# A change to a kernel

A Trainium2 kernel in Tile. Each change is traced through the code before it is run; then its result is given, and at the end why.

## The inputs

From the reference program:

~~~python
D_MODEL = 2048
BATCH = 1
SEQ = 512
DEPTH = 1
D_MIX = D_MODEL
CHUNK = 128
SGU_GROUPS = 8
SGU_DIM = (D_MIX // 2) // SGU_GROUPS
SGU_WIDTH = SGU_GROUPS * SGU_DIM
HEAD_DIM = 64
N_Q_HEADS = (D_MIX // 2) // HEAD_DIM
N_KV_HEADS = 2
WINDOW = 128
ATTN_WIDTH = N_Q_HEADS * HEAD_DIM
KV_WIDTH = N_KV_HEADS * HEAD_DIM
IN_WIDTH = 2 * SGU_WIDTH + ATTN_WIDTH + 2 * KV_WIDTH
PEER_HEADS = 8
N_KEYS = 128
N_EXPERTS = N_KEYS * N_KEYS
PEER_TOPK = 16
D_QUERY = 256
EXPERT_BLOCK = 128
EPS = 1e-6
kernel_name = "hybrid_gmlp_swa_sink_peer_block"
_first_inputs = setup_inputs
_narrow_inputs = setup_inputs
_drawn_inputs = setup_inputs
def setup_inputs(seed: int = 0) -> dict:
    key = jax.random.key(seed)
    ks = jax.random.split(key, 16)
    L = DEPTH
    def nrm(k, shape, scale):
        return jax.random.normal(k, shape, jnp.float32) * scale
    return {
        "x": nrm(ks[0], (BATCH, SEQ, D_MODEL), 1.0),
        "norm1_g": 1.0 + nrm(ks[1], (L, D_MODEL), 0.01),
        "w_in": nrm(ks[2], (L, D_MODEL, IN_WIDTH), D_MODEL ** -0.5),
        "sgu_ln_g": 1.0 + nrm(ks[3], (L, SGU_GROUPS, SGU_DIM), 0.01),
        "sgu_ln_b": nrm(ks[4], (L, SGU_GROUPS, SGU_DIM), 0.01),
        "w_spatial": nrm(ks[5], (L, SGU_GROUPS, CHUNK, CHUNK), CHUNK ** -0.5),
        "b_spatial": 1.0 + nrm(ks[6], (L, SGU_GROUPS, CHUNK), 0.01),
        "attn_sinks": nrm(ks[7], (L, N_Q_HEADS), 0.5),
        "w_out": nrm(ks[8], (L, D_MIX, D_MODEL), D_MIX ** -0.5),
        "norm2_g": 1.0 + nrm(ks[9], (L, D_MODEL), 0.01),
        "w_query": nrm(ks[10], (L, D_MODEL, PEER_HEADS * D_QUERY), D_MODEL ** -0.5),
        "sub_keys": nrm(ks[11], (L, 2, N_KEYS, D_QUERY // 2), (D_QUERY // 2) ** -0.5),
        "expert_down": nrm(ks[12], (L, N_EXPERTS, D_MODEL), D_MODEL ** -0.5),
        "expert_up": nrm(ks[13], (L, N_EXPERTS, D_MODEL), PEER_HEADS ** -0.5),
        "norm_f_g": 1.0 + nrm(ks[14], (D_MODEL,), 0.01),
    }
def setup_inputs(seed=0):
    import zlib
    import numpy as np
    out = dict(_first_inputs(seed))
    spreads = {}
    factors = {}
    for name, (base, spread) in spreads.items():
        noise = np.random.default_rng([zlib.crc32(name.encode()), seed]).standard_normal(out[name].shape)
        drawn = base * np.exp(spread * noise) if base else spread * noise
        out[name] = __import__('jax').numpy.asarray(drawn.astype(out[name].dtype))
    for name, factor in factors.items():
        out[name] = (out[name] * factor).astype(out[name].dtype)
    return out
def setup_inputs(seed=0):
    out = dict(_narrow_inputs(seed))
    wider = {'norm1_g': 4.32,
     'sgu_ln_g': 7.29,
     'sgu_ln_b': 7.58,
     'b_spatial': 5.83,
     'attn_sinks': 11.51,
     'norm2_g': 3.79,
     'norm_f_g': 6.27}
    for name, times in wider.items():
        mean = out[name].mean()
        out[name] = (mean + times * (out[name] - mean)).astype(out[name].dtype)
    return out
def setup_inputs(seed=0):
    import zlib
    import numpy as np
    out = dict(_drawn_inputs(seed))
    spreads = {}
    factors = {}
    for name, (base, spread) in spreads.items():
        noise = np.random.default_rng([zlib.crc32(name.encode()), seed]).standard_normal(out[name].shape)
        drawn = base * np.exp(spread * noise) if base else spread * noise
        out[name] = __import__('jax').numpy.asarray(drawn.astype(out[name].dtype))
    for name, factor in factors.items():
        out[name] = (out[name] * factor).astype(out[name].dtype)
    return out
~~~

## The kernel

This version passes the check below. Parts that the changes do not touch are left out, as marked.

~~~python
from collections import deque
from contextlib import ExitStack
import concourse.bass as bass
import concourse.tile as tile
from concourse import mybir
from concourse.masks import make_identity
from concourse._compat import with_exitstack
F32 = mybir.dt.float32
F32R = mybir.dt.float32r
BF16 = mybir.dt.bfloat16
I32 = mybir.dt.int32
U32 = mybir.dt.uint32
AF = mybir.ActivationFunctionType
OP = mybir.AluOpType
AX = mybir.AxisListType
PSUM = bass.MemoryType.PSUM
DRAM = bass.MemoryType.DRAM
P = 128
D = 2048
T = 512
NB = T // P
KT = D // P
# ... lines 23 to 25 left out
PH = 8
TOPK = 16
NK = 128
EPS = 1e-6
ND = 3
TD = ND * P
GB = ND
# ... lines 33 to 38 stand in the diff
class Filler:
    def __init__(self):
# ... lines 41 to 46 stand in the diff
    def tick(self, budget, pace=0.0):
        later, self.later = self.later, []
        for f in later:
# ... lines 50 to 61 stand in the diff
                self.credit -= 1.0
                self.paced.popleft()()
    def drain(self):
        while self.q or self.later:
            self.tick(1e9)
        while self.paced:
            self.paced.popleft()()
class Stream:
    LOAD, SPLIT = 2, 2
# ... lines 71 to 76 stand in the diff
            i = self.loaded
            self.raw[i] = self.pool.tile([P, 2048], F32, name="wraw", bufs=2)
            self.nc.sync.dma_start(self.raw[i], self.chunks[i])
            self.loaded += 1
    def make(self, n):
        while self.split < min(n, 2 * len(self.chunks)):
            p = self.split
            self.load(p // 2 + 1)
            src = self.raw[p // 2][:, (p % 2) * 1024:(p % 2 + 1) * 1024]
# ... lines 86 to 92 stand in the diff
                del self.raw[p // 2]
                self.load(p // 2 + 1 + self.LOAD)
    def get(self, p):
        self.make(p + 1 + self.SPLIT)
        return self.parts.pop(p)
@with_exitstack
def block_kernel(ctx, tc, a, out):
    nc = tc.nc
    ctx.enter_context(tc.manual_schedule())
    def mm3(ps, w, x, start, stop):
        (wh, wl), (xh, xl) = w, x
        nc.tensor.matmul(ps, wh, xh, start=start, stop=False)
        nc.tensor.matmul(ps, wh, xl, start=False, stop=False)
        nc.tensor.matmul(ps, wl, xh, start=False, stop=stop)
    def bcast(ap, n):
        return bass.AP(tensor=ap.tensor, offset=ap.offset, ap=[[0, P], [1, n]])
    const = ctx.enter_context(tc.tile_pool(name="const", bufs=1))
    wpool = ctx.enter_context(tc.tile_pool(name="wpool", bufs=2))
    dram = ctx.enter_context(tc.tile_pool(name="dram", bufs=1, space=DRAM))
    a_dram = dram.tile([NPRE, P, TD], F32, name="a_dram")
    g_dram = dram.tile([NTG, P, NK * TG], F32, name="g_dram")
    order = []
    done = 0
    for c in range(NCHUNK):
        need = min(NK, max(NPRE, CB * (c + 1) + 1))
        while done < need:
            order.append(("d", done))
            done += 1
        order.append(("u", c))
    chunks = [a["win"][i] for i in range(26)]
    chunks += [a["wout"][i] for i in range(16)]
    chunks += [a["wq"][i] for i in range(16)]
    for kind, i in order:
        if kind == "d":
            chunks.append(a["down"][i])
# ... lines 128 to 133 stand in the diff
    x_rows = a["x"].rearrange("(b p) d -> b p d", p=P)
    xs = []
    for b in range(NB):
        xt = pin.tile([P, D], F32, name=f"xt{b}")
        nc.sync.dma_start(xt, x_rows[b])
        xs.append(xt)
        if b == 0:
            gbc = pin.tile([P, D], F32, name="gbc")
            nc.scalar.dma_start(gbc, bcast(a["norm1_g"], D))
    W.load(2)
    ident = const.tile([P, P], F32, name="ident")
    make_identity(nc, ident)
# ... lines 146 to 150 left out
    half = const.tile([P, 32], F32, name="half")
    nc.gpsimd.memset(half, -0.5)
    subk = const.tile([P, 2, NK], F32, name="subk")
    nc.scalar.dma_start(subk, a["subk"].rearrange("i p k -> p i k"))
    def rstd_of(pool, sums, n, scale):
        v = pool.tile([P, n], F32, name="var")
        nc.vector.tensor_scalar(v, sums, scale, EPS, op0=OP.mult, op1=OP.add)
        r = pool.tile([P, n], F32, name="rstd", bufs=4)
        nc.gpsimd.tensor_tensor(r, v, half[:, :n], op=OP.pow)
        return r
    def to_columns(src, pairs, pool, tag, col):
        hi, lo = pairs
        for q in range(4):
            ps = pool.tile([P, 4, P], F32, name=tag)
            for j in range(4):
                k = 4 * q + j
                nc.tensor.transpose(ps[:, j, :], src[:, k * P:(k + 1) * P], ident)
            h = hi[:, 4 * q:4 * q + 4, col:col + P]
            nc.scalar.copy(h, ps)
            nc.vector.tensor_sub(lo[:, 4 * q:4 * q + 4, col:col + P], ps, h.bitcast(F32))
    ps1 = tc.alloc_tile_pool(name="ps1", bufs=1, space=PSUM, reuse_waits="tile")
    acc_tile = lambda: ps1.tile([P, 512], F32, name="acc", bufs=5)
    tr_tile = lambda: ps1.tile([P, 512], F32, name="tr", bufs=3)
    pmix = tc.alloc_tile_pool(name="pmix", bufs=1, side="right")
    uT = pmix.tile([P, GROUPS, T], F32, name="uT")
    qT = pmix.tile([P, GROUPS, T], F32, name="qT")
    phT = tc.alloc_tile_pool(name="phT", bufs=1, side="right")
    hT = [phT.tile([P, KT, T], F32R, name=f"hT{i}") for i in range(2)]
    class Tr:
        def tile(self, shape, dt, name):
# ... lines 181 to 191 stand in the diff
    vT = pa.tile([P, T], F32, name="vT")
    va = pa.tile([P, NB, P], F32, name="va")
    vg = pa.tile([P, NB, GROUPS * P], F32, name="vg")
    lng = pa.tile([P, GROUPS * P], F32, name="lng")
# ... lines 196 to 200 left out
    nc.scalar.dma_start(sink, bcast(a["sinks"], HEADS))
    nc.scalar.dma_start(lng, bcast(a["ln_g"], GROUPS * P))
    nc.scalar.dma_start(lnb, bcast(a["ln_b"], GROUPS * P))
    nc.scalar.dma_start(bsb.rearrange("p g t -> p (g t)"), bcast(a["b_s"], GROUPS * P))
    for g in range(GROUPS):
        nc.gpsimd.affine_select(out=wsT[:, g, :], in_=wsT[:, g, :], pattern=[[1, P]],
                                compare_op=OP.is_ge, fill=0.0, base=0, channel_multiplier=-1)
    mask = pa.tile([P, 2 * P], F32, name="mask")
    nc.gpsimd.memset(mask, 0.0)
    nc.gpsimd.affine_select(out=mask, in_=mask, pattern=[[1, 2 * P]], compare_op=OP.is_ge,
                            fill=-BIG, base=-1, channel_multiplier=-1)
    nc.gpsimd.affine_select(out=mask, in_=mask, pattern=[[-1, 2 * P]], compare_op=OP.is_ge,
                            fill=-BIG, base=P, channel_multiplier=1)
    def column_tile(evac):
        nonlocal piece
        ps = acc_tile()
        for h in range(2):
            hi, lo = W.get(piece)
            piece += 1
            for k in range(8):
                kt = 8 * h + k
                mm3(ps, (hi[:, k * P:(k + 1) * P], lo[:, k * P:(k + 1) * P]),
                    (hT[0][:, kt, :], hT[1][:, kt, :]), kt == 0, kt == KT - 1)
            if h == 1:
                evac(ps)
            fill.tick(2.5)
    column_tile(lambda ps: nc.scalar.copy(kT, ps))
    column_tile(lambda ps: nc.scalar.copy(vT, ps))
    def v_rows():
        t = tr_tile()
        for b in range(NB):
            nc.tensor.transpose(t[:, b * P:(b + 1) * P], vT[:, b * P:(b + 1) * P], ident)
        nc.scalar.copy(va.rearrange("p b d -> p (b d)"), t)
    fill.add(0.0, v_rows)
    for i in range(8):
        column_tile(lambda ps, i=i: nc.scalar.copy(qT[:, i, :], ps))
    def attention(b):
# ... lines 238 to 240 left out
        def heads(hf):
            rows = slice(hf * HD, (hf + 1) * HD)
# ... lines 243 to 246 left out
            def scores():
                for hp in range(4):
# ... lines 249 to 254 left out
                    nc.vector.scalar_tensor_tensor(
                        s[:, 2 * hp:2 * hp + 2, :w],
                        ps[:, :2 * w].rearrange("p (j k) -> p j k", j=2), HD ** -0.5,
                        mask[:, None, 2 * P - w:].to_broadcast([P, 2, w]),
                        op0=OP.mult, op1=OP.add)
                nc.vector.tensor_reduce(mx, s[:, :, :w], axis=AX.X, op=OP.max)
# ... lines 261 to 263 left out
                for l in range(8):
                    nc.scalar.activation(s[:, l, :w], s[:, l, :w], AF.Exp, bias=neg[:, l:l + 1],
                                         accum_out=den[:, l:l + 1])
# ... lines 267 to 270 left out
            def turn(hps):
                for hp in hps:
                    ps = tr_tile()
                    for j in range(2):
                        for kb in range(nk):
                            nc.tensor.transpose(ps[:, (j * nk + kb) * P:(j * nk + kb + 1) * P],
                                                s[:, 2 * hp + j, kb * P:(kb + 1) * P], ident)
# ... lines 278 to 307 left out
    steps = []
    for b in range(NB):
        heads, columns = attention(b)
        steps.append((heads, 0))
        steps.append((heads, 1))
        steps.append((columns, None))
    def flat():
        for f, hf in steps:
            if hf is None:
# ... lines 317 to 319 left out
    for f in flat():
        fill.add(2.0, f if f is not None else (lambda: None))
    for cg in range(2):
        ps = [acc_tile() for _ in range(NB)]
        for i in range(8):
            hi, lo = W.get(piece)
            piece += 1
            for b in range(NB):
                for k in range(2):
                    kt = 2 * i + k
                    mm3(ps[b], (hT[0][:, kt, b * P:(b + 1) * P], hT[1][:, kt, b * P:(b + 1) * P]),
                        (hi[:, k * 512:(k + 1) * 512], lo[:, k * 512:(k + 1) * 512]),
# ... lines 332 to 334 left out
            fill.tick(1.0)
    def layernorm(b):
# ... lines 337 to 341 left out
        r = rstd_of(pa, mv[:, :, 1], GROUPS, 1.0)
        def rest():
            for g in range(GROUPS):
                v = vg[:, b, g * P:(g + 1) * P]
                nc.vector.tensor_scalar(v, v, mv[:, g, 0:1], r[:, g:g + 1], op0=OP.subtract,
                                        op1=OP.mult)
# ... lines 348 to 351 left out
    for g in range(GROUPS):
        if g < 2:
            for b in (2 * g, 2 * g + 1):
                rests.append(layernorm(b))
        elif g == 2:
            for f in rests:
                f()
        column_tile(lambda ps, g=g: nc.scalar.activation(uT[:, g, :], ps, AF.Gelu))
        def gate(g):
            ps = tr_tile()
            for b in range(NB):
# ... lines 363 to 365 left out
            nc.vector.tensor_tensor(tmp.rearrange("p (b t) -> p b t", b=NB),
                                    ps.rearrange("p (b t) -> p b t", b=NB),
                                    bsb[:, g:g + 1, :].to_broadcast([P, NB, P]), op=OP.add)
# ... lines 369 to 373 left out
    fill.drain()
    pa.release()
    phT.release()
    pn = tc.alloc_tile_pool(name="pn", bufs=1, reuse_waits="tile")
    pmx = tc.alloc_tile_pool(name="pmx", bufs=1, reuse_waits="tile")
    mix = []
    for r in range(KT):
        src = uT[:, r, :] if r < 8 else qT[:, r - 8, :]
        hi = pmx.tile([P, T], F32R, name=f"mxh{r}")
        lo = pmx.tile([P, T], F32R, name=f"mxl{r}")
        nc.scalar.copy(hi, src)
        nc.vector.tensor_sub(lo, src, hi.bitcast(F32))
        mix.append((hi, lo))
    pmix.release()
    pacc = ctx.enter_context(tc.tile_pool(name="pacc", bufs=1, side="right", reuse_waits="tile"))
    acc = [pacc.tile([P, D], F32, name=f"x{b}") for b in range(NB)]
    h2g = pacc.tile([P, D], F32, name="h2g")
    for b in range(NB):
        nc.scalar.dma_start(acc[b], x_rows[b])
    gb2 = pn.tile([P, D], F32, name="gb2")
# ... lines 394 to 399 stand in the diff
            hi, lo = W.get(piece)
            piece += 1
            for b in range(NB):
                for k in range(2):
                    r = 2 * i + k
                    mm3(ps[b], (mix[r][0][:, b * P:(b + 1) * P], mix[r][1][:, b * P:(b + 1) * P]),
                        (hi[:, k * 512:(k + 1) * 512], lo[:, k * 512:(k + 1) * 512]),
                        r == 0, r == KT - 1)
                if i == 7:
# ... lines 409 to 436 stand in the diff
    def best16(src, v, k):
        nc.vector.max(v[:, :8], src)
        nc.vector.max_index(k[:, :8], v[:, :8], src)
        nc.vector.match_replace(out=src, in_to_replace=v[:, :8], in_values=src, imm_value=-BIG)
        nc.vector.max(v[:, 8:], src)
        nc.vector.max_index(k[:, 8:], v[:, 8:], src)
# ... lines 443 to 454 stand in the diff
        def f():
            ps = tr_tile()
            for c in range(4):
                nc.tensor.transpose(ps[:, c * P:(c + 1) * P], qg_rows[:, c * P:(c + 1) * P], ident)
            qg = pq.tile([P, 4, P], F32, name="qg")
            nc.scalar.copy(qg.rearrange("p c t -> p (c t)"), ps)
            for b in (GB, *range(ND)):
                ps = tr_tile()
                for c in range(4):
# ... lines 464 to 470 stand in the diff
        return f
    pq = tc.alloc_tile_pool(name="pq", bufs=1, reuse_waits="tile")
    pending = None
    for g in range(4):
        cols = [acc_tile() for _ in range(4)]
        rows = acc_tile()
        for i in range(8):
            hi, lo = W.get(piece)
            piece += 1
            for k in range(2):
                kt = 2 * i + k
                for c in range(4):
                    w = slice(k * 512 + c * P, k * 512 + (c + 1) * P)
                    mm3(cols[c][:, :TD], (hi[:, w], lo[:, w]), (h2d[0][:, kt, :], h2d[1][:, kt, :]),
                        kt == 0, kt == KT - 1)
                w = slice(k * 512, (k + 1) * 512)
                mm3(rows, (h2gT[0][:, kt, :], h2gT[1][:, kt, :]), (hi[:, w], lo[:, w]),
# ... lines 488 to 494 stand in the diff
        qr = pq.tile([P, 512], F32, name="qr")
# ... lines 496 to 514 stand in the diff
                oh4 = oh.rearrange("p (h k) r -> p h k r", h=PH)
                nc.vector.tensor_tensor(oh4, oh4,
                                        keyf[:, :, i, None, :].to_broadcast([P, PH, TOPK, TOPK]),
                                        op=OP.mult)
# ... lines 519 to 524 stand in the diff
            nc.scalar.activation(z, z, AF.Exp)
            sm = small[:, 3, 0:PH]
# ... lines 527 to 555 stand in the diff
        def quad(n):
            def f():
                t = eT[0]
                p1 = pear.tile([P, 4, P], F32, name="p1", bufs=2)
                p2 = pear.tile([P, 4, P], F32, name="p2", bufs=2)
                for j in range(4):
                    c = 4 * n + j
                    if n % 2:
                        nc.scalar.activation(p1[:, j, :], iota, AF.Abs, bias=t[:, 0, c:c + 1])
                    nc.vector.tensor_scalar(p2[:, j, :], iota, t[:, 1, c:c + 1],
                                            t[:, 2, c:c + 1], op0=OP.is_equal, op1=OP.mult)
                if n % 2:
                    nc.scalar.activation(p1, p1, AF.Relu, bias=1.0, scale=-1.0)
                else:
                    nc.vector.tensor_tensor(
                        p1, niota[:, None, :].to_broadcast([P, 4, P]),
                        t[:, 0, 4 * n:4 * n + 4, None].to_broadcast([P, 4, P]), op=OP.is_equal)
                def products():
                    ps = tr2()
                    for j in range(4):
# ... lines 576 to 583 stand in the diff
                                       ps.rearrange("p (t h k) -> p h k t", t=4, h=2)[:, h])
                    if n % 8 == 7:
                        for h in range(2):
                            half = slice(h * NK * TG // 2, (h + 1) * NK * TG // 2)
                            nc.scalar.dma_start(g_dram[4 * b + n // 8][:, half],
# ... lines 589 to 601 stand in the diff
        pending()
    last_scores()
    ph2g.release()
# ... lines 605 to 620 stand in the diff
    ga = {}
    g4 = {}
    a_sb = {}
    def g_load(n):
        if n < NK // 4 and n not in g4:
            t = late["pg"].tile([P, NTG, 4 * TG], F32, name="g4", bufs=2)
            nc.sync.dma_start(t, g_dram[:, :, n * 4 * TG:(n + 1) * 4 * TG].rearrange("g p c -> p g c"))
# ... lines 628 to 634 stand in the diff
        g_load(b // 4)
        t = a_sb.pop(b)
        t3 = t.rearrange("p (g t) -> p g t", g=NTG)
        g = g4[b // 4][:, :, (b % 4) * TG:(b % 4 + 1) * TG]
        nc.vector.tensor_tensor(t3, t3, g, op=OP.mult)
        hi = late["pg"].tile([P, TD], F32R, name="gah", bufs=10)
        lo = late["pg"].tile([P, TD], F32R, name="gal", bufs=10)
        nc.scalar.copy(hi, t)
        nc.vector.tensor_sub(lo, t, hi.bitcast(F32))
        ga[b] = (hi, lo)
        if b % 4 == 3:
            del g4[b // 4]
# ... lines 647 to 654 stand in the diff
            src, j, h = units[u]
            t = late["pg"].tile([P, D // 2], F32, name="row", bufs=4)
            nc.gpsimd.indirect_dma_start(
                out=t, out_offset=None, in_=src,
                in_offset=bass.IndirectOffsetOnAxis(ap=idx[:, j, h:h + 1], axis=0))
            rows_of[u] = t
    def unit(u):
        def f():
            t = rows_of.pop(u)
# ... lines 664 to 680 stand in the diff
    tick_no = 0
    def tick():
        nonlocal tick_no
        tick_no += 1
        if "pg" in late:
            fill.tick(0.0, pace)
        else:
            fill.tick(2.3)
    pace = 0.0
    def down(b):
        nonlocal piece
        ps = ps2.tile([P, TD], F32, name="dn", bufs=2)
        for h in range(2):
            hi, lo = W.get(piece)
            piece += 1
            for k in range(8):
                kt = 8 * h + k
                w = slice(k * P, (k + 1) * P)
                mm3(ps, (hi[:, w], lo[:, w]), (h2d[0][:, kt, :], h2d[1][:, kt, :]),
                    kt == 0, kt == KT - 1)
# ... lines 701 to 719 stand in the diff
                for k in range(2):
                    j = 2 * i + k
                    e = ga[CB * c + j]
                    for b in range(ND):
                        t = slice(b * P, (b + 1) * P)
                        mm3(ps[b], (e[0][:, t], e[1][:, t]),
# ... lines 726 to 776 stand in the diff
    w = inp["w_in"][0].reshape(KT, P, 3328)
    def column(cols):
        return w[:, :, cols].transpose(1, 0, 2).reshape(P, 2048)
    win = [column(slice(3072, 3200)), column(slice(3200, 3328))]
    for i in range(8):
        q = np.concatenate([w[:, :, 2048 + i * HD:2048 + (i + 1) * HD],
                            w[:, :, 2048 + (8 + i) * HD:2048 + (9 + i) * HD]], axis=2)
        win.append(q.transpose(1, 0, 2).reshape(P, 2048))
    for g in range(2):
        for j in range(4):
            win.append(w[4 * j:4 * j + 4, :, 1024 + g * 512:1024 + (g + 1) * 512]
                       .transpose(1, 0, 2).reshape(P, 2048))
    win += [column(slice(g * P, (g + 1) * P)) for g in range(8)]
# ... lines 790 to 792 left out
    heads = wo[1024:].reshape(2, 8, HD, D).transpose(1, 0, 2, 3).reshape(1024, D)
    dn = inp["expert_down"][0]
    up = inp["expert_up"][0]
    return {
        "x": c(inp["x"].reshape(T, D)),
        "norm1_g": c(inp["norm1_g"].reshape(D)),
        "norm2_g": c(inp["norm2_g"].reshape(D)),
        "norm_f_g": c(inp["norm_f_g"].reshape(D)),
# ... lines 801 to 809 left out
        "down": c(dn.reshape(NK, NK, KT, P).transpose(1, 3, 2, 0).reshape(NK, P, 2048)),
        "up": c(up.reshape(NK, NCHUNK, 2, 4, 4, 512).transpose(1, 4, 2, 0, 3, 5)
                .reshape(NCHUNK * 8, P, 2048)),
        "down_rows": c(dn.reshape(2 * NK * NK, D // 2)),
        "up_rows": c(up.reshape(2 * NK * NK, D // 2)),
    }
def kernel(**inputs):
# ... lines 817 to 821 left out
    for name, v in lay_out({k: np.asarray(v) for k, v in inputs.items()}).items():
        arrays[f"in_{name}"] = v
        aps[name] = nc.dram_tensor(f"in_{name}", v.shape, mybir.dt.from_np(v.dtype),
                                   kind="ExternalInput").ap()
    out = nc.dram_tensor("out", (T, D), F32, kind="ExternalOutput").ap()
# ... lines 827 to 829 left out
    return r.results[0]["out"].reshape(1, T, D)
~~~

## The check

Each version is built for the chip and then run in the instruction-level simulator with its race detector on. The run must end, and the outputs must be finite and agree with the reference within bounds. A version can fail by a data race, a semaphore race, a deadlock, NaN or inf, wrong values, a read of memory that it has not written, or a refusal by the build. The simulator fills memory that was never written with NaN and refuses most reads of bytes that still belong to an earlier tile. Tile gives a tile its slot at its first write; tiles of one tag take their slots in the order in which the code first writes them, while other ready work may be reordered; a deadlock over slots is found when the kernel is built.

## Change 1, to the kernel above

~~~diff
--- before.py
+++ after.py
@@ -33,6 +33,7 @@
 CB = 8
 NCHUNK = NK // CB
 NPRE = 40
+OPEN = NPRE - 2
 TG = 32
 NTG = TD // TG
 BIG = 3.0e38
@@ -41,6 +42,7 @@
         self.q = deque()
         self.paced = deque()
         self.later = []
+        self.left = 0.0
         self.credit = 0.0
     def add(self, cost, fn):
         self.q.append((cost, fn))
@@ -50,12 +52,13 @@
             r = f()
             if r is not None:
                 self.later.append(r)
-        while self.q and budget > 0:
+        self.left = min(self.left, 0.0) + budget
+        while self.q and self.left > 0:
             cost, fn = self.q.popleft()
             r = fn()
             if r is not None:
                 self.later.append(r)
-            budget -= cost
+            self.left -= cost
         if not self.q:
             self.credit += pace
             while self.paced and self.credit >= 1.0:
@@ -71,6 +74,7 @@
     def __init__(self, nc, pool, chunks):
         self.nc, self.pool, self.chunks = nc, pool, chunks
         self.raw, self.parts = {}, {}
+        self.on_pool = []
         self.loaded = self.split = 0
     def load(self, n):
         while self.loaded < min(n, len(self.chunks)):
@@ -86,7 +90,8 @@
             hi = self.pool.tile([P, 1024], F32R, name="whi", bufs=4)
             lo = self.pool.tile([P, 1024], F32R, name="wlo", bufs=4)
             self.nc.scalar.copy(hi, src)
-            self.nc.vector.tensor_sub(lo, src, hi.bitcast(F32))
+            eng = self.nc.gpsimd if any(p in r for r in self.on_pool) else self.nc.vector
+            eng.tensor_sub(lo, src, hi.bitcast(F32))
             self.parts[p] = (hi, lo)
             self.split += 1
             if p % 2:
@@ -128,6 +133,7 @@
         else:
             chunks += [a["up"][8 * i + j] for j in range(8)]
     W = Stream(nc, wpool, chunks)
+    W.on_pool = [range(0, 4), range(2 * 42 - 2, 2 * 58)]
     fill = Filler()
     piece = 0
     pin = tc.alloc_tile_pool(name="pin", bufs=1)
@@ -181,11 +187,13 @@
             return ps1.tile(shape, dt, name="tr", bufs=3)
     ss = pin.tile([P, NB], F32, name="ss")
     junk = pin.tile([P, D], BF16, name="junk")
-    for b in range(NB):
-        nc.scalar.activation(junk, xs[b], AF.Square, accum_out=ss[:, b:b + 1])
-        r = rstd_of(pin, ss[:, b:b + 1], 1, 1.0 / D)
-        nc.vector.scalar_tensor_tensor(xs[b], xs[b], r, gbc, op0=OP.mult, op1=OP.mult)
-        to_columns(xs[b], hT, Tr(), "tr", b * P)
+    for b in range(NB + 1):
+        if b < NB:
+            nc.scalar.activation(junk, xs[b], AF.Square, accum_out=ss[:, b:b + 1])
+            r = rstd_of(pin, ss[:, b:b + 1], 1, 1.0 / D)
+            nc.vector.scalar_tensor_tensor(xs[b], xs[b], r, gbc, op0=OP.mult, op1=OP.mult)
+        if b:
+            to_columns(xs[b - 1], hT, Tr(), "tr", (b - 1) * P)
     pin.release()
     pa = tc.alloc_tile_pool(name="pa", bufs=1, reuse_waits="tile")
     kT = pa.tile([P, T], F32, name="kT")
@@ -394,6 +402,8 @@
     nc.scalar.dma_start(gb2, bcast(a["norm2_g"], D))
     ss4 = pn.tile([P, NB, 4], F32, name="ss4")
     junk = pn.tile([P, 512], BF16, name="junk2")
+    sst = pn.tile([P, NB], F32, name="sst")
+    r2 = []
     for q in range(4):
         ps = [acc_tile() for _ in range(NB)]
         for i in range(8):
@@ -409,28 +419,32 @@
                     y = acc[b][:, q * 512:(q + 1) * 512]
                     nc.vector.tensor_add(y, ps[b], y)
                     nc.scalar.activation(junk, y, AF.Square, accum_out=ss4[:, b, q:q + 1])
+                    if q == 3:
+                        nc.vector.tensor_reduce(sst[:, b:b + 1], ss4[:, b, :], axis=AX.X, op=OP.add)
+                        r2.append(rstd_of(pn, sst[:, b:b + 1], 1, 1.0 / D))
     pmx.release()
     ph2 = tc.alloc_tile_pool(name="ph2", bufs=1, side="right", reuse_waits="tile")
     h2d = [ph2.tile([P, KT, TD], F32R, name=f"h2d{i}") for i in range(2)]
+    psc = tc.alloc_tile_pool(name="psc", bufs=1, side="right", reuse_waits="tile")
     ph2g = tc.alloc_tile_pool(name="ph2g", bufs=1, side="right", reuse_waits="tile")
     h2gT = [ph2g.tile([P, KT, P], F32R, name=f"h2gT{i}") for i in range(2)]
-    sst = pn.tile([P, NB], F32, name="sst")
-    nc.vector.tensor_reduce(sst, ss4, axis=AX.X, op=OP.add)
-    r2 = rstd_of(pn, sst, NB, 1.0 / D)
+    turned = []
     for b in range(NB):
         if b == GB:
             dst, col, parts = h2g, 0, h2gT
         else:
             dst, col, parts = pn.tile([P, D], F32, name="xn", bufs=2), b * P, h2d
-        nc.vector.scalar_tensor_tensor(dst, acc[b], r2[:, b:b + 1], gb2, op0=OP.mult, op1=OP.mult)
-        to_columns(dst, parts, Tr(), "tr", col)
+        nc.vector.scalar_tensor_tensor(dst, acc[b], r2[b], gb2, op0=OP.mult, op1=OP.mult)
+        turned.append((dst, parts, Tr(), "tr", col))
+        if b:
+            to_columns(*turned.pop(0))
+    to_columns(*turned.pop(0))
     pn.release()
     ptk = ctx.enter_context(tc.tile_pool(name="ptk", bufs=1, reuse_waits="tile"))
     idx = ptk.tile([P, P, 2], I32, name="idx")
     gate_g = ptk.tile([P, P], F32, name="gate_g")
     wgt = ptk.tile([P, P], F32, name="wgt")
     psel = tc.alloc_tile_pool(name="psel", bufs=1, reuse_waits="tile")
-    val = [psel.tile([P, PH, 2, TOPK], F32, name=f"val{b}") for b in range(NB)]
     key = [psel.tile([P, PH, 2, TOPK], U32, name=f"key{b}") for b in range(NB)]
     top = [psel.tile([P, PH, TOPK], F32, name=f"top{b}") for b in range(NB)]
     pos = [psel.tile([P, PH, TOPK], U32, name=f"pos{b}") for b in range(NB)]
@@ -443,12 +457,13 @@
     def choose(b, g, h, s):
         def f():
             hh = 2 * g + h
+            val = psc.tile([P, 2, TOPK], F32, name="val", bufs=2)
             for i in range(2):
-                best16(s[:, (2 * h + i) * NK:(2 * h + i + 1) * NK], val[b][:, hh, i, :],
+                best16(s[:, (2 * h + i) * NK:(2 * h + i + 1) * NK], val[:, i, :],
                        key[b][:, hh, i, :])
-            cand = psel.tile([P, TOPK, TOPK], F32, name="cand")
-            nc.vector.tensor_tensor(cand, val[b][:, hh, 0, :, None].to_broadcast([P, TOPK, TOPK]),
-                                    val[b][:, hh, 1:2, :].to_broadcast([P, TOPK, TOPK]), op=OP.add)
+            cand = psc.tile([P, TOPK, TOPK], F32, name="cand")
+            nc.vector.tensor_tensor(cand, val[:, 0, :, None].to_broadcast([P, TOPK, TOPK]),
+                                    val[:, 1:2, :].to_broadcast([P, TOPK, TOPK]), op=OP.add)
             best16(cand.rearrange("p a b -> p (a b)"), top[b][:, hh, :], pos[b][:, hh, :])
         return f
     def score_group(g, qd, qg_rows):
@@ -464,7 +479,7 @@
                     q = qg[:, c, :] if b == GB else qd[:, c, b * P:(b + 1) * P]
                     nc.tensor.matmul(ps[:, c * NK:(c + 1) * NK], q, subk[:, c % 2, :],
                                      start=True, stop=True)
-                s = psel.tile([P, 4 * NK], F32, name="sc", bufs=4)
+                s = psc.tile([P, 4 * NK], F32, name="sc", bufs=4)
                 nc.scalar.copy(s, ps)
                 for h in range(2):
                     fill.add(4.0, choose(b, g, h, s))
@@ -488,7 +503,7 @@
                     kt == 0, kt == KT - 1)
             if i == 0 and pending is not None:
                 pending()
-            fill.tick(3.5)
+            fill.tick(5.0)
         qd = pq.tile([P, 4, TD], F32, name="qd")
         for c in range(4):
             nc.scalar.copy(qd[:, c, :], cols[c][:, :TD])
@@ -496,19 +511,21 @@
         nc.scalar.copy(qr, rows)
         pending = score_group(g, qd, qr)
     def decode(b):
-        small = psel.tile([P, 4, P], F32, name="dec")
-        ints = psel.tile([P, 2, P], U32, name="deci")
-        keyf = psel.tile([P, PH, 2, TOPK], F32, name="keyf")
-        flat = pos[b].rearrange("p h k -> p (h k)")
-        ef = pear.tile([P, 3, P], F32, name="ef")
+        t = {}
         def first():
+            t["small"] = small = pear.tile([P, 4, P], F32, name="dec")
+            t["keyf"] = keyf = pear.tile([P, PH, 2, TOPK], F32, name="keyf")
+            t["ef"] = pear.tile([P, 3, P], F32, name="ef")
+            ints = pear.tile([P, 2, P], U32, name="deci")
+            flat = pos[b].rearrange("p h k -> p (h k)")
             nc.vector.tensor_scalar(ints[:, 0, :], flat, 4, None, op0=OP.logical_shift_right)
             nc.vector.tensor_scalar(ints[:, 1, :], flat, TOPK - 1, None, op0=OP.bitwise_and)
             nc.vector.tensor_copy(small[:, 0:2, :], ints)
             nc.vector.tensor_copy(keyf, key[b])
         def pick(i):
             def f():
-                oh = psel.tile([P, P, TOPK], BF16, name="oh")
+                small, keyf, ef = t["small"], t["keyf"], t["ef"]
+                oh = pear.tile([P, P, TOPK], BF16, name="oh")
                 nc.vector.tensor_tensor(oh, small[:, i, :, None].to_broadcast([P, P, TOPK]),
                                         iota[:, None, :TOPK].to_broadcast([P, P, TOPK]),
                                         op=OP.is_equal)
@@ -519,6 +536,7 @@
                 nc.vector.tensor_reduce(ef[:, i, :], oh, axis=AX.X, op=OP.add)
             return f
         def gates():
+            small = t["small"]
             z = small[:, 2, :].rearrange("p (h k) -> p h k", h=PH)
             nc.vector.tensor_tensor(z, top[b], top[b][:, :, 0:1].to_broadcast([P, PH, TOPK]),
                                     op=OP.subtract)
@@ -527,29 +545,26 @@
             nc.vector.tensor_reduce(sm, z, axis=AX.X, op=OP.add)
             inv = small[:, 3, PH:2 * PH]
             nc.vector.reciprocal(inv, sm)
-            dst = gate_g if b == GB else ef[:, 2, :]
+            dst = gate_g if b == GB else t["ef"][:, 2, :]
             nc.vector.tensor_tensor(dst.rearrange("p (h k) -> p h k", h=PH), z,
                                     inv[:, :, None].to_broadcast([P, PH, TOPK]), op=OP.mult)
-        fill.add(0.6, first)
-        fill.add(6.5, pick(0))
-        fill.add(6.5, pick(1))
-        fill.add(0.8, gates)
-        return ef
-    def gather_index(ef):
+        return t, [(0.8, first), (6.6, pick(0)), (6.6, pick(1)), (0.9, gates)]
+    def gather_index(t):
         def f():
+            ef = t["ef"]
             e = ef[:, 2, :]
             nc.vector.tensor_scalar(e, ef[:, 0, :], 2.0 * NK, None, op0=OP.mult)
             nc.vector.scalar_tensor_tensor(idx[:, :, 0], ef[:, 1, :], 2.0, e, op0=OP.mult,
                                            op1=OP.add)
             nc.vector.tensor_scalar(idx[:, :, 1], idx[:, :, 0], 1.0, None, op0=OP.add)
         return f
-    def table(b, ef):
+    def table(b, choice):
         eT = {}
         def turn():
             ps = tr2()
             for i in range(3):
-                nc.tensor.transpose(ps[:, i * P:(i + 1) * P], ef[:, i, :], ident)
-            t = pear.tile([P, 3, P], F32, name="eT")
+                nc.tensor.transpose(ps[:, i * P:(i + 1) * P], choice["ef"][:, i, :], ident)
+            t = pear.tile([P, 3, P], F32, name="eT", bufs=2)
             nc.scalar.mul(t[:, 0, :], ps[:, :P], -1.0)
             nc.scalar.copy(t[:, 1:3, :].rearrange("p a t -> p (a t)"), ps[:, P:3 * P])
             eT[0] = t
@@ -576,8 +591,13 @@
                         nc.tensor.matmul(ps[:, j * P:(j + 1) * P], p1[:, j, :], p2[:, j, :],
                                          start=True, stop=True)
                     if n % 8 == 0:
+                        if "pool" not in stage:
+                            psc.release()
+                            stage["pool"] = tc.alloc_tile_pool(name="pst", bufs=1, side="right",
+                                                               reuse_waits="tile")
                         for h in range(2):
-                            stage[h] = pear.tile([P, NK // 2, TG], F32, name="stage", bufs=3)
+                            stage[h] = stage["pool"].tile([P, NK // 2, TG], F32, name="stage",
+                                                          bufs=4)
                     o = 4 * (n % 8)
                     for h in range(2):
                         nc.scalar.copy(stage[h][:, :, o:o + 4],
@@ -589,13 +609,12 @@
                                                 stage[h].rearrange("p k t -> p (k t)"))
                 return products
             return f
-        fill.add(0.5, turn)
-        for n in range(32):
-            fill.add(1.35, quad(n))
+        return turn, [quad(n) for n in range(32)]
     stage = {}
     ps1.release()
     ps2 = ctx.enter_context(tc.tile_pool(name="ps2", bufs=1, space=PSUM, reuse_waits="tile"))
-    tr2 = lambda: ps2.tile([P, 512], F32, name="tr", bufs=2)
+    pst2 = tc.alloc_tile_pool(name="pst2", bufs=1, space=PSUM, reuse_waits="tile")
+    tr2 = lambda: pst2.tile([P, 512], F32, name="tr", bufs=2)
     def last_scores():
         nonlocal tr_tile
         tr_tile = tr2
@@ -605,16 +624,36 @@
     pq.release()
     pear = tc.alloc_tile_pool(name="pear", bufs=1, reuse_waits="tile")
     def start_tables():
-        ef = decode(GB)
-        fill.add(0.4, gather_index(ef))
+        choice, steps = decode(GB)
+        for step in steps:
+            fill.add(*step)
+        fill.add(0.4, gather_index(choice))
+        choice, steps = decode(0)
+        for step in steps:
+            fill.add(*step)
+        turn, quads = table(0, choice)
+        fill.add(6.0, lambda: turn)
         for b in range(ND):
-            ef = decode(b)
-            table(b, ef)
+            ahead = []
+            if b + 1 < ND:
+                choice, steps = decode(b + 1)
+                next_turn, next_quads = table(b + 1, choice)
+                ahead = [*steps, (2.0, lambda t=next_turn: t)]
+            for n, f in enumerate(quads):
+                fill.add(1.4, f)
+                if n >= 4 and n % 4 == 0 and ahead:
+                    fill.add(*ahead.pop(0))
+            if b + 1 < ND:
+                quads = next_quads
     start_tables()
     late = {}
     def open_late():
         pear.release()
         psel.release()
+        stage["pool"].release()
+        pst2.release()
+        pgp = ctx.enter_context(tc.tile_pool(name="pgp", bufs=1, space=PSUM, reuse_waits="tile"))
+        late["half"] = pgp.tile([P, D // 2], F32, name="half_row")
         pg = ctx.enter_context(tc.tile_pool(name="pg", bufs=1, reuse_waits="tile"))
         late["pg"] = pg
         late["dots"] = pg.tile([P, P, 2], F32, name="dots")
@@ -628,7 +667,7 @@
             g4[n] = t
     def a_load(b):
         if b < NPRE and b not in a_sb:
-            t = late["pg"].tile([P, TD], F32, name="aa", bufs=3)
+            t = late["pg"].tile([P, TD], F32, name="aa", bufs=4)
             nc.sync.dma_start(t, a_dram[b])
             a_sb[b] = t
     def make_ga(b):
@@ -647,8 +686,7 @@
             g_load(b // 4 + 1)
     n_down = a["down_rows"]
     n_up = a["up_rows"]
-    units = [(n_down, j, h) for j in range(P) for h in range(2)]
-    units += [(n_up, j, h) for j in range(P) for h in range(2)]
+    units = [(src, j, h) for src in (n_down, n_up) for h in range(2) for j in range(P)]
     rows_of = {}
     def fetch(u):
         if u < len(units):
@@ -664,17 +702,21 @@
             src, j, h = units[u]
             dots = late["dots"]
             cols = slice(h * D // 2, (h + 1) * D // 2)
+            half = late["half"]
+            if j == 0:
+                nc.scalar.copy(half, (h2g if src is n_down else acc[GB])[:, cols])
             if src is n_down:
-                jk = late["pg"].tile([P, D // 2], BF16, name="jk")
-                nc.vector.scalar_tensor_tensor(jk, t, 1.0, h2g[:, cols], op0=OP.mult, op1=OP.mult,
+                nc.vector.scalar_tensor_tensor(t, t, 1.0, half, op0=OP.mult, op1=OP.mult,
                                                accum_out=dots[:, j, h:h + 1])
                 if u == 2 * P - 1:
                     nc.vector.tensor_tensor(wgt, dots[:, :, 0], dots[:, :, 1], op=OP.add)
                     nc.scalar.activation(wgt, wgt, AF.Gelu)
                     nc.vector.tensor_mul(wgt, wgt, gate_g)
             else:
-                y = acc[GB][:, cols]
-                nc.vector.scalar_tensor_tensor(y, t, wgt[:, j:j + 1], y, op0=OP.mult, op1=OP.add)
+                nc.vector.scalar_tensor_tensor(half, t, wgt[:, j:j + 1], half, op0=OP.mult,
+                                               op1=OP.add)
+                if j == P - 1:
+                    nc.scalar.copy(acc[GB][:, cols], half)
             fetch(u + 4)
         return f
     n_ticks = sum(2 if k == "d" else 16 for k, _ in order)
@@ -701,19 +743,31 @@
             if h == 0:
                 tick()
         if b < NPRE:
-            t = pear.tile([P, TD], F32, name="asp", bufs=2)
+            if b < OPEN:
+                t = pear.tile([P, TD], F32, name="asp", bufs=2)
+            else:
+                t = late["pg"].tile([P, TD], F32, name="aa", bufs=4)
             nc.scalar.activation(t, ps, AF.Gelu)
             nc.scalar.dma_start(a_dram[b], t)
         else:
-            t = late["pg"].tile([P, TD], F32, name="aa", bufs=3)
+            t = late["pg"].tile([P, TD], F32, name="aa", bufs=4)
             nc.scalar.activation(t, ps, AF.Gelu)
             a_sb[b] = t
             make_ga(b)
         tick()
     def up(c):
         nonlocal piece
+        nxt = CB * (c + 1) if CB * (c + 1) < NPRE else None
         for q in range(4):
+            if nxt is not None and q in (1, 2):
+                for j in range(2):
+                    if q == 1:
+                        a_load(nxt + j)
+                    else:
+                        make_ga(nxt + j)
+                        a_load(nxt + 2 + j)
             ps = [ps2.tile([P, 512], F32, name="up", bufs=4) for _ in range(ND)]
+            cols = slice(q * 512, (q + 1) * 512)
             for i in range(4):
                 hi, lo = W.get(piece)
                 piece += 1
@@ -726,51 +780,77 @@
                             (hi[:, k * 512:(k + 1) * 512], lo[:, k * 512:(k + 1) * 512]),
                             j == 0, j == CB - 1)
                         if j == CB - 1:
-                            y = acc[b][:, q * 512:(q + 1) * 512]
+                            y = acc[b][:, cols]
                             nc.vector.tensor_add(y, ps[b], y)
-                    nxt = CB * (c + 1) + j
+                            if c == NCHUNK - 1:
+                                nc.scalar.activation(late["junk"], y, AF.Square,
+                                                     accum_out=late["ss"][:, b, q:q + 1])
+                                e2 = nc.vector if q == 3 else nc.gpsimd
+                                e2.tensor_mul(y, y, late["gf"][:, cols])
+                                if q == 3:
+                                    last_norm(b)
                     if q == 3:
                         del ga[CB * c + j]
-                        if CB * (c + 1) < NPRE:
-                            a_load(nxt)
-                            if j >= 1:
-                                make_ga(nxt - 1)
-                            if j == CB - 1:
-                                make_ga(nxt)
+                        if nxt is not None and j < CB - 2:
+                            make_ga(nxt + 2 + j)
+                            if j < CB - 4:
+                                a_load(nxt + 4 + j)
                 tick()
+    o_rows = out.rearrange("(b p) d -> b p d", p=P)
+    def open_last():
+        ph2.release()
+        pfin = ctx.enter_context(tc.tile_pool(name="pfin", bufs=1, side="right",
+                                              reuse_waits="tile"))
+        late["fin"] = pfin
+        late["gf"] = pfin.tile([P, D], F32, name="gf")
+        nc.scalar.dma_start(late["gf"], bcast(a["norm_f_g"], D))
+        late["junk"] = pfin.tile([P, 512], BF16, name="junk3")
+        late["ss"] = pfin.tile([P, NB, 4], F32, name="ss3")
+    def last_norm(b):
+        pfin = late["fin"]
+        sf = pfin.tile([P, 1], F32, name="sf", bufs=4)
+        nc.vector.tensor_reduce(sf, late["ss"][:, b, :], axis=AX.X, op=OP.add)
+        r = rstd_of(pfin, sf, 1, 1.0 / D)
+        if b % 2:
+            nc.scalar.mul(acc[b], acc[b], r)
+        else:
+            nc.vector.tensor_scalar_mul(acc[b], acc[b], r)
+        nc.sync.dma_start(o_rows[b], acc[b])
+    def gathered_norm():
+        y = acc[GB]
+        for q in range(4):
+            cols = slice(q * 512, (q + 1) * 512)
+            nc.scalar.activation(late["junk"], y[:, cols], AF.Square,
+                                 accum_out=late["ss"][:, GB, q:q + 1])
+            nc.vector.tensor_mul(y[:, cols], y[:, cols], late["gf"][:, cols])
+        last_norm(GB)
+    def start_gather():
+        nonlocal pace
+        pace = len(units) / (n_ticks - tick_no - 24.0)
+        for u in range(4):
+            fetch(u)
+        for u in range(len(units)):
+            fill.paced.append(unit(u))
     for kind, i in order:
-        if kind == "d":
-            down(i)
-            if i == NPRE - 1:
-                fill.drain()
-                open_late()
-                left = n_ticks - tick_no
-                pace = len(units) / (left - 24.0)
-                for u in range(4):
-                    fetch(u)
-                for u in range(len(units)):
-                    fill.paced.append(unit(u))
-                a_load(0)
-                a_load(1)
-                for b in range(CB):
-                    a_load(b + 2)
-                    make_ga(b)
-        else:
+        if kind == "u":
             up(i)
+            continue
+        down(i)
+        if i == OPEN - 1:
+            fill.drain()
+            open_late()
+            start_gather()
+            for b in range(3):
+                a_load(b)
+        elif OPEN <= i < NPRE:
+            for b in range(4 * (i - OPEN), 4 * (i - OPEN) + 4):
+                make_ga(b)
+                if b + 3 < CB:
+                    a_load(b + 3)
+        elif i == NK - 1:
+            open_last()
+            fill.paced.append(gathered_norm)
     fill.drain()
-    fin = late["pg"]
-    ph2.release()
-    pfin = ctx.enter_context(tc.tile_pool(name="pfin", bufs=1, side="right", reuse_waits="tile"))
-    gf = pfin.tile([P, D], F32, name="gf")
-    nc.scalar.dma_start(gf, bcast(a["norm_f_g"], D))
-    junk = pfin.tile([P, D], BF16, name="junk3")
-    o_rows = out.rearrange("(b p) d -> b p d", p=P)
-    sf = pfin.tile([P, NB], F32, name="sf")
-    for b in (GB, *range(ND)):
-        nc.scalar.activation(junk, acc[b], AF.Square, accum_out=sf[:, b:b + 1])
-        r = rstd_of(pfin, sf[:, b:b + 1], 1, 1.0 / D)
-        nc.vector.scalar_tensor_tensor(acc[b], acc[b], r, gf, op0=OP.mult, op1=OP.mult)
-        nc.sync.dma_start(o_rows[b], acc[b])
 def lay_out(inp):
     import numpy as np
     c = np.ascontiguousarray
~~~

### Trace

1. Hunks in order.
- `OPEN = 38`.
- `Filler` keeps `self.left`, so overspent budget carries over.
- `Stream` sends some `tensor_sub` to GpSimd (`whi`, `wlo`).
- `to_columns` lags the first norm by one block.
- `sst`/`r2` become per block (`var`, `rstd`).
- A right-side pool `psc` takes `val`, `cand`, `sc`.
- `decode` tiles move to `pear`; `eT` gets two slots.
- `stage` moves to pool `pst` with four slots.
- PSUM `tr` moves to `pst2`, later replaced by `pgp` and `half_row`.
- Gather units are reordered and accumulate in PSUM; `jk` goes.
- `aa` has four slots, and the `make_ga` order changes.
- The final norm is folded into `up(15)`.

2. GpSimd split. `eng.tensor_sub(lo, src, hi.bitcast(F32))` has only SBUF operands, so the ban on GpSimd in PSUM is not met. `range(0, 4)` is the first two chunks; pieces 82 to 115 are the last w_out chunk and all of wq.

3. Norms. Block b is scaled, then block b-1 is turned. At b=4 only block 3 is turned, so all four reach `hT`. In the second norm, `rstd` has four slots for four live `r2[b]`. `xn` has two slots: its third write comes after `to_columns` of block 0. `sst[:, b:b+1]` is written only after `ss4[:, b, 3]`. Closed.

4. Pool stack. Right side: `pacc`, `ph2`, `psc`, `ph2g`. `ph2g.release()` comes before the first `products`, which does `psc.release()` and opens `pst`. Is a `choose` still queued then? No: the eight from `last_scores` precede the tables in the FIFO. `open_late` releases `pear`, `psel`, `pst`, `pst2`; `open_last` then finds `ph2` on top. Closed.

5. Space in the table phase, bytes per partition.
- `wpool` 49152, `pacc` 40960, `ph2` 49152: 139264.
- `ptk` 2048 and `psel` 8192.
- `pear`: 2048+1024+1536+1024+4096+3072+8192+3072 = 24064.
- `pst`: 4 × 8192 = 32768.

The sum is 206336 plus `const`. The late phase is 139264 + 2048 + 66560 = 207872 plus `const`. Before the change that phase took 1536 less for `aa` and 2048 more for `jk`: 208384 plus `const`, which built. Both phases fit below it.

6. PSUM. `dn` takes two banks, `up` four, `tr` two: eight. After `pst2.release()`, `half_row` is 1024 fp32, two banks. Each `scalar_tensor_tensor` has one PSUM tensor (`half`) and SBUF `t`. The Trainium skill's PSUM page allows VectorE one PSUM tensor input and 4-byte writes, which this respects. Closed.

7. Filler accounting. In group 3, eight chooses of 4.0 meet eight ticks of 5.0, so the queue empties and no debt remains. The downs before `OPEN` give 76 ticks of 2.3, or 174.8. Queue by cumulative cost: chooses 32; GB decode and index 47.3; decode 0 62.2; turn 0 68.2; quads 0 with `ahead` 129.9; quads 1 through n=20 with four decode steps 174.2; then turn 2; total 236.4. About 61.6 is unspent when `fill.drain()` runs.

8. Is `eT[0]` missing for table 2 in the drain? `tick(1e9)` runs old `later` entries first, then the whole queue. The turn item starts at 174.2, below 174.8, so tick 76 pops it and puts `turn` in `later`. The drain then runs it before any quad of table 2. Turn 0 costs 6.0 against at most 2.3 left, so it ends its tick; turn 1 starts at 112.5, well before table 1. No KeyError, by a margin of 0.6.

9. The drain then emits quads 21 to 31 and 0 to 31 before their `products`. `p1`, `p2` and `tr` have two slots each. Can this lock? Quad 23 waits for product 21 to release its slot; product 21 needs only written operands and a `tr` slot freed by a copy. If ACT were held strictly to code order, the Abs of quad 25 would wait for product 23, which waits for the copy of product 21 queued behind that Abs: a cycle. The stated rule fixes code order only for first writes within one tag and lets other ready work move ahead. The copy of product 21 is ready and of another tag, so it may pass. The dependences alone hold no cycle: product n needs product n-2's copy, and quad n needs product n-2. `stage` first writes stay in order too, with four slots and a DMA draining each pair. This closes under reordering; what `manual_schedule` restricts is not shown, so it stays the main risk.

10. Attention in the first half also runs at a lower rate under the carry, leaving more for its own `fill.drain()`. Its steps are left out and decide nothing here.

11. `aa` and `ga`. After down 37: loads 0, 1, 2. Down 38 takes the fourth `aa`. `make_ga(0..3)` interleave with loads 3 to 6, each new tile following a consumed one. Down 39 has 4, 5, 6 beside it: four live. Then `make_ga(4)`, load 7, and 5 to 7.
- `up(0)`: q=1 loads 8, 9; q=2 makes 8, 9 and loads 10, 11, giving ten live `ga` for ten slots. At q=3, `del ga[0]` follows its last matmul, then `make_ga(10)` and load 12; j=5 makes 15.
- `up(3)` ends at 39, reading `a_dram[38]` and `a_dram[39]` after their writes. From c=4 `nxt` is None, and downs leave at most nine live `ga`.

12. Gather order. Down units run h=0 for all j, then h=1; `u == 2 * P - 1` is still the last, so both `dots` columns exist before `wgt`. At j=0 `half` is loaded; for up units j=127 copies it back to `acc[GB]`. `half` inside `f` is local, so `rstd_of` still sees the constant.

13. Final norm. At c=15, Square reads y before the `gf` product; q=3 completes `ss`, then `last_norm(b)` scales by `rstd`. Algebraically this equals the old y·r·gf. `gathered_norm` is appended after every unit in the paced FIFO, and a tick of `up(15)` runs it. `open_last` follows down 127, the last use of `h2d`.

14. Forecast. No certain fault was found in values, slots, space or legality. The riskiest access is the batch of `p1`/`p2` writes in the drain, closed by the rule that ready work of other tags may overtake. If code order bound ACT there, a deadlock would come first. A pass is the likelier result.

Verdict before the run: it passes the check (chance of passing: 63 in 100).

### Result

The version deadlocked.

~~~text
DeadlockException: Deadlock detected!
Tile tr_9613 (needed by I-9614, InstMatmult from kernel.py::591) is waiting for a slot of tag 'tr' (without tag= or offset=, a tile's tag is its name) of pool 'pst2' (bufs=2); all of that tag's slots are held by tr_9599, tr_9606.
Tile p1_9246 (needed by I-9248, InstActivation from kernel.py::579) is waiting for a slot of tag 'p1' (without tag= or offset=, a tile's tag is its name) of pool 'pear' (bufs=2); all of that tag's slots are held by p1_9228, p1_9239.
Tile p2_9247 (needed by I-9249, InstTensorScalarPtr from kernel.py::580) is waiting for a slot of tag 'p2' (without tag= or offset=, a tile's tag is its name) of pool 'pear' (bufs=2); all of that tag's slots are held by p2_9229, p2_9240.
If the tiles on a line above must be live at the same time, raise bufs= for their tag or give some of them another tag.
  line 907, in kernel: with tile.TileContext(nc) as tc:
~~~

## Trying a fix

Step 9 describes this cycle and then lets it close by reordering. The message denies that: `tr_9599` and `tr_9606` keep their slots, product 23 needs `tr_9613`, and the Abs I-9248 of quad 25 needs `p1_9246`. The drain must place each quad's products before more quads.

~~~diff
--- before.py
+++ after.py
@@ -67,5 +67,5 @@
     def drain(self):
         while self.q or self.later:
-            self.tick(1e9)
+            self.tick(1.0)
         while self.paced:
             self.paced.popleft()()
~~~

A budget of 1.0 is below a quad's 1.4, so each drain tick emits at most one quad, and its products open the next tick. Two slots of `p1`, `p2` and `tr` then suffice in code order. Debt grows back by 1.0 a tick, so the drain ends. The same method also drains the attention work, whose steps are partly left out; ordinary ticks already interleave it. A hidden fault in the late phase is the remaining risk. Chance of passing: 77 in 100.

The patched version passed the check.

The run confirms that the build no longer deadlocks and that the outputs hold in the simulator; the patched version was not run on a chip. The patch cures the fault. It gives up emitting quads far ahead of their products in a drain, and keeps the carry and every pool. It also applies to the drain after attention, whose steps are partly left out and which no run tested alone. At the last `fill.drain()` the queue is already empty, so the patch changes nothing there. The slots do not demand products after every single quad, as "before more quads" above suggests: two quads before their products, as in the ticks of the kernel before the change, fit two slots as well.

## Why change 1 failed

The deciding rule is that each engine keeps code order under the printed `tc.manual_schedule()`, across tags as well; the message shows it holding on ScalarE, where the ready copy of product 21 does not pass the waiting Abs of quad 25. The kernel before the change discarded overspend, so a tick of 2.3 took at most two quads at 1.35 before their products came up, and the queue was empty before `fill.drain()` ran. That protected the two slots. With the carry, quads 21 to 31 of table 1 and all of table 2 were still queued, and `self.tick(1e9)` emitted them all before product 21.

On a chip. The build stops while the instructions are being ordered, so no program exists and nothing reaches a chip.

The trace in hindsight. Step 9 wrote the cycle and then closed it with "may pass", which assumed that ScalarE work of another tag overtakes here. The printed `ctx.enter_context(tc.manual_schedule())` was a reason against relying on that reordering; step 9 named it and still set it aside. Step 14 repeated the closure for the riskiest access and ranked a pass first.

Step 7's count was right: the message's ids agree with a drain that begins at quad 21 of table 1. What neither step asked was why the kernel before the change never drained quads in bulk: without the carry its queue ended before its 80 ticks did. The patched version gives the drain a small step, which it did not have before the change either, and leaves the carry alone.

To carry over. Where a change to filler budgets lets a drain emit many deferred producers before their consumers under `manual_schedule`, walk each engine in code order against the slot counts of every tag in the chain. Do not count on ready work of another tag to break the cycle.
